# Transformer block chain: feed-forward, depthwise convolution, latent attention and gated mixing

A Trainium2 kernel in Tile, and a series of changes to it. Each change is traced through the code, then its result is given.

The kernel carries two 128-row token tiles through feed-forward, convolution, latent-attention and mixing stages, with weights streamed by DMA into `raw` and split into `whi` and `wlo` pieces so that three matmuls make one product of higher precision. In `conv`, `glu` makes gated columns, `turn` transposes them into `ut`, and `ship` sends a window of `ut` through a DRAM tile into a `shifted` tile that holds four shifted copies. `taps_pe` multiplies these by diagonal weights on TensorE for channel blocks 1 to 7, `taps_dve` does block 0 on VectorE after a first tap on ScalarE, and `squares` adds each block's squares into `total[t]`. `inverse` and `normed` turn that sum into a row scale, and `out_rows` applies the last projection. Semaphores are derived from tile accesses, and a tile waits for a free slot of its tag, granted in code order of first writes.

## The inputs

The reference program's inputs, by name, type and shape:

~~~text
x: float32 [1, 256, 1024]
positions: int32 [1, 256]
ffn_norm1: float32 [2, 1024]
ffn1_w1: float32 [2, 1024, 2816]
ffn1_w3: float32 [2, 1024, 2816]
ffn1_w2: float32 [2, 2816, 1024]
mix_norm: float32 [2, 1024]
ffn_norm2: float32 [2, 1024]
ffn2_w1: float32 [2, 1024, 2816]
ffn2_w3: float32 [2, 1024, 2816]
ffn2_w2: float32 [2, 2816, 1024]
conv_w_pw1: float32 [1, 1024, 2048]
conv_w_dw: float32 [1, 31, 1024]
conv_norm: float32 [1, 1024]
conv_w_pw2: float32 [1, 1024, 1024]
mla_w_a: float32 [1, 1024, 832]
mla_q_norm: float32 [1, 512]
mla_kv_norm: float32 [1, 256]
mla_w_uq: float32 [1, 512, 8, 192]
mla_w_ukv: float32 [1, 256, 8, 256]
mla_w_o: float32 [1, 1024, 1024]
final_norm: float32 [1024]
c_2: float32 [1, 1024]
positions_2: int32 [1, 256]
w_mod_2: float32 [1, 1024, 9216]
b_mod_2: float32 [1, 9216]
norm_ffn1_2: float32 [1, 1024]
w_ffn1_in_2: float32 [1, 1024, 5632]
w_ffn1_out_2: float32 [1, 2816, 1024]
norm_mix_2: float32 [1, 1024]
w_in_2: float32 [1, 1024, 4352]
qn_a_2: float32 [1, 64]
kn_a_2: float32 [1, 64]
sink_a_2: float32 [1, 8]
qn_b_2: float32 [1, 64]
kn_b_2: float32 [1, 64]
lam_q1_2: float32 [1, 64]
lam_k1_2: float32 [1, 64]
lam_q2_2: float32 [1, 64]
lam_k2_2: float32 [1, 64]
subln_b_2: float32 [1, 128]
w_branch_a_2: float32 [1, 512, 1024]
w_branch_b_2: float32 [1, 512, 1024]
w_out_2: float32 [1, 1024, 1024]
norm_ffn2_2: float32 [1, 1024]
w_ffn2_in_2: float32 [1, 1024, 5632]
w_ffn2_out_2: float32 [1, 2816, 1024]
~~~

## The kernel

This version passes the check below. Parts that the changes do not touch are left out, as marked.

~~~python
from contextlib import ExitStack, contextmanager
import numpy as np
import concourse.bass as bass
import concourse.tile as tile
from concourse import mybir
from concourse.masks import make_identity
from concourse._compat import with_exitstack
F32 = mybir.dt.float32
F32R = mybir.dt.float32r
BF16 = mybir.dt.bfloat16
I32 = mybir.dt.int32
AF = mybir.ActivationFunctionType
ALU = mybir.AluOpType
AX = mybir.AxisListType
PSUM = bass.MemoryType.PSUM
P = 128
S = 256
D = 1024
NF = 11
UN = 2048
KW = 31
EPS = 1e-6
LAM0 = 0.8 - 0.6 * 1.0
NEG = -1e30
R_RAW, R_HI, R_LO, R_W2 = 4, 16, 16, 8
class Build:
    def __init__(self, ctx, tc, a):
        self.tc, self.nc, self.a = tc, tc.nc, a
        pool = lambda name, **kw: ctx.enter_context(tc.tile_pool(name=name, bufs=1, **kw))
        self.sb = pool("sb")
        self.ps = pool("ps", space=PSUM)
        self.pinned = False
        self.last = None
        self.n = 0
        self.gtag = "wk"
        self.flip = 0
    def t(self, shape, dt=F32, tag=None, bufs=1, pool=None):
        self.n += 1
        return (pool or self.sb).tile(shape, dt, tag=tag, bufs=bufs, name=f"{tag}_{self.n}")
    def bank(self, shape=(P, 512), tag="wk", dt=F32):
        return self.t(list(shape), dt, tag=tag, bufs=4, pool=self.ps)
    def small(self, w=1):
        return self.t([P, w], tag=f"sm{w}", bufs=8)
    def raw(self, src, w=UN, step=UN):
        r = self.t([P, UN], tag="raw", bufs=R_RAW)
        for i in range(0, w, step):
            s = slice(i, min(i + step, w))
            self.nc.sync.dma_start(out=r[:, s], in_=src[:, s])
        return r
    def unit(self, src, n=512, pool=None):
        r = self.raw(src, 4 * n)
        return [self.piece(r, i, n, pool) for i in range(4)]
    def piece(self, r, i, n=512, pool=None):
        hi = self.t([P, 512], F32R, tag="whi", bufs=R_W2 if pool else R_HI, pool=pool)
        lo = self.t([P, 512], F32R, tag="wlo", bufs=R_W2 if pool else R_LO, pool=pool)
        u = hi[:, :n], lo[:, :n]
        self.split(*u, r[:, i * n : i * n + n])
        return u
    def split(self, hi, lo, src, scale=None):
        nc = self.nc
        if scale is None:
            i = nc.scalar.copy(hi, src)
            j = nc.vector.tensor_tensor(out=lo, in0=src, in1=hi.bitcast(F32), op=ALU.subtract)
        else:
            i = nc.scalar.mul(hi, src, scale)
            j = nc.vector.scalar_tensor_tensor(
                out=lo, in0=src, scalar=scale, in1=hi.bitcast(F32), op0=ALU.mult, op1=ALU.subtract
            )
        self.last = i, j
    @contextmanager
    def in_turn(self):
        with ExitStack() as s:
            for i in self.last:
                s.enter_context(self.tc.issue_after(i.ins))
            yield
    def pin(self, i):
        return self.tc.keep_in_program_order(i) if self.pinned else i
    def matmul(self, *args, **kw):
        return self.pin(self.nc.tensor.matmul(*args, **kw))
    def transpose(self, out, src, ident):
        return self.pin(self.nc.tensor.transpose(out, src, ident))
    def mm3(self, out, a, b, start, stop):
        mm = self.matmul
        mm(out, a[0], b[0], start=start, stop=False)
        mm(out, a[0], b[1], start=False, stop=False)
        mm(out, a[1], b[0], start=False, stop=stop)
    def bcast(self, src, w, tag, bufs=1, pool=None):
        t = self.t([P, w], tag=tag, bufs=bufs, pool=pool)
        self.nc.sync.dma_start(out=t, in_=src.partition_broadcast(P))
        return t
    def rsqrt_mean(self, ssq, n, w=1):
        v = self.small(w)
        self.nc.vector.tensor_scalar(
            out=v, in0=ssq, scalar1=1.0 / n, scalar2=EPS, op0=ALU.mult, op1=ALU.add
        )
        return self.pow_half(v, w)
    def pow_half(self, v, w=1):
        r = self.small(w)
        self.nc.gpsimd.tensor_tensor(
            out=r, in0=v, in1=self.mhalf[:, :1].to_broadcast([P, w]), op=ALU.pow
        )
        return r
    def sum_squares(self, src, n, scale=1.0):
        ssq = self.small()
        junk = self.t([P, 512], tag="junk").bitcast(BF16)
        self.nc.scalar.activation(junk[:, :n], src, AF.Square, scale=scale, accum_out=ssq)
        return ssq
    def rstd(self, src, n, scale=1.0):
        return self.rsqrt_mean(self.sum_squares(src, n, scale), n)
# ... lines 110 to 138 left out
    def xpair(self, t):
        return (
            self.t([P, 8, P], F32R, tag=f"xh{t}"),
            self.t([P, 8, P], F32R, tag=f"xl{t}"),
        )
    def turn_in(self, t, y, gain=None):
        def post():
            self.x[t] = x = self.xpair(t)
            if gain is None:
                return self.transposed(y, 8, *x)
            for split in self.gained(y, x, gain):
                split()
        return post
    def flush(self):
        for post in self.pending:
            post()
        self.pending = []
    def prep(self, t, gain):
        self.rs[t] = self.rstd_row(self.h[t])
        return self.turn_in(t, self.h[t], gain)
    def start(self, units, gain):
        nc, x = self.nc, self.a["x"]
        dma = nc.sync.dma_start
        raw, pieces = [], [[], []]
        for t in range(2):
# ... lines 164 to 166 left out
            raw.append(self.raw(units[t], step=512))
        self.pinned = True
        self.x = [self.xpair(t) for t in range(2)]
        def split(*steps):
            for f in steps:
                with self.in_turn() if self.last else ExitStack():
                    f()
        def piece(i):
            return lambda: pieces[i].append(self.piece(raw[i], len(pieces[i])))
# ... lines 176 to 191 left out
    def warm_pe(self, n):
        ps = self.bank()
        for _ in range(n):
            self.matmul(ps, self.zeros[:, :P], self.zeros, start=True, stop=True)
    def scaled(self, y, src, scale):
        for q in range(2):
            s = slice(q * 512, q * 512 + 512)
            self.nc.vector.tensor_mul(y[:, s], src[:, s], scale[:, s])
    def shifted(self, y, r, shift):
        for q in range(2):
            s = slice(q * 512, q * 512 + 512)
            self.nc.vector.scalar_tensor_tensor(
                out=y[:, s], in0=y[:, s], scalar=r[:, :1], in1=shift[:, s],
                op0=ALU.mult, op1=ALU.add,
            )
    def prep_mod(self, t, scale, shift):
        y = self.t([P, D], tag="y", bufs=2)
        r = self.rstd_row(self.h[t])
        self.scaled(y, self.h[t], scale)
        self.shifted(y, r, shift)
        self.rs[t] = None
        return self.turn_in(t, y)
    def between(self, t, scale, shift):
        nc = self.nc
        y = self.t([P, D], tag="y", bufs=2)
# ... lines 217 to 227 left out
        )
        self.shifted(y, self.pow_half(v), shift)
        r1 = self.rsqrt_mean(s1, D)
        nc.vector.tensor_scalar(
# ... lines 232 to 235 left out
    def cols(self, t, units, n, ps=None, ks=range(8)):
        if ps is None:
            ps = self.bank(tag=self.gtag)
        for k in ks:
            a = tuple(x[:, k, :] for x in self.x[t])
            self.mm3(ps[:, :n], a, units[k // 4][k % 4], k == 0, k == 7)
        return ps
    def rows(self, acc, a, unit, start, stop):
        for nh in range(2):
            for kk in range(2):
                self.mm3(
                    acc[nh], tuple(x[:, kk, :] for x in a), unit[2 * kk + nh],
                    start and kk == 0, stop and kk == 1,
                )
    def ffn(self, w, finish, after, mid=None, slow=False, begun=None):
        nc, tc = self.nc, self.tc
        with tc.tile_pool(name=f"ffn{self.n}", bufs=1) as fp:
# ... lines 253 to 256 left out
            def up(j):
                u[j] = [self.unit(w[3 * j + i]) for i in range(2)]
            def down_in(j):
                w2[j] = self.unit(w[3 * j + 2], pool=fp)
            def load(j):
                up(j)
                down_in(j)
            def gate(j, t, ps):
                sc = 1.0 if self.rs[t] is None else self.rs[t][:, :1]
                sg = self.t([P, 256], tag="sg", bufs=2, pool=fp)
                nc.scalar.activation(sg, ps[:, :256], AF.Silu, scale=sc)
                g[j, t] = self.t([P, 256], tag="gg", bufs=3, pool=fp)
                nc.vector.scalar_tensor_tensor(
                    out=g[j, t], in0=ps[:, 256:], scalar=sc, in1=sg, op0=ALU.mult, op1=ALU.mult
                )
            def gu(j, t):
                gate(j, t, self.cols(t, u[j], 512))
            def turn(j, t):
                hi = self.t([P, 2, P], F32R, tag=f"gh{t}", bufs=2, pool=fp)
                lo = self.t([P, 2, P], F32R, tag=f"gl{t}", bufs=2, pool=fp)
                self.transposed(g[j, t], 2, hi, lo)
                g[j, t] = hi, lo
            def down(j, t):
                self.rows(acc[t], g[j, t], w2[j], j == 0, j == NF - 1)
            if begun:
# ... lines 282 to 284 left out
                with self.in_turn():
                    up(1)
                turn(0, 0)
                gu(1, 0)
                down_in(0)
                turn(0, 1)
                gu(1, 1)
                turn(1, 0)
                down_in(1)
            else:
                load(0)
                load(1)
                gu(0, 0)
                gu(1, 0)
                self.flush()
                turn(0, 0)
                gu(0, 1)
                turn(1, 0)
                gu(1, 1)
                turn(0, 1)
            down(0, 0)
            turn(1, 1)
            down(0, 1)
            self.pinned = False
            for j in range(2, NF - 1):
                load(j)
                gu(j, 0)
                gu(j, 1)
                if mid:
                    mid(j)
                for t in range(2):
                    down(j - 1, t)
                    turn(j, t)
            j = NF - 1
            load(j)
            gu(j, 0)
            down(j - 1, 0)
            turn(j, 0)
            ps = self.cols(1, u[j], 512, ks=range(4))
            down(j, 0)
# ... lines 325 to 327 left out
            down(j - 1, 1)
            turn(j, 1)
            if not slow:
                post()
# ... lines 332 to 336 left out
    def out_rows(self, x, units, finish, after, mid=None):
        acc, done, post = {}, [0, 0], []
        def step(order):
            for c in order:
                if c in "pm":
                    (post[0] if c == "p" else mid)()
                    continue
                t = int(c)
                if t not in acc:
                    acc[t] = [self.bank(tag="acc") for _ in range(2)]
                i = done[t]
                z = tuple(v[:, 2 * i : 2 * i + 2] for v in x[t])
                self.rows(acc[t], z, units[i], i == 0, i == 3)
                done[t] += 1
                if i == 3:
                    finish(t, acc[t])
                    (self.pending if t else post).append(after(t))
        return step
    def add_whole(self, t, acc):
        for nh in range(2):
            s = slice(nh * 512, nh * 512 + 512)
            self.nc.vector.tensor_add(self.h[t][:, s], acc[nh], self.h[t][:, s])
    def add_half(self, t, acc):
        for nh in range(2):
            s = slice(nh * 512, nh * 512 + 512)
            self.nc.vector.scalar_tensor_tensor(
                out=self.h[t][:, s], in0=acc[nh], scalar=0.5, in1=self.h[t][:, s],
                op0=ALU.mult, op1=ALU.add,
            )
# ... lines 366 to 383 left out
    def warm(self, func):
        w = self.small()
        self.nc.scalar.activation(w, self.mhalf, func)
    def gain(self, name):
        g = self.t([P, 8], tag="gcol", bufs=2)
        self.nc.sync.dma_start(out=g, in_=self.a[name])
        return g
    def copy(self, out, src):
        self.flip ^= 1
        if self.flip:
            self.nc.scalar.copy(out, src)
        else:
            self.nc.vector.tensor_copy(out, src)
    def rotary(self):
        nc, a = self.nc, self.a
        pos_i = self.t([P, 4], I32, tag="pos_i")
        for i, name in enumerate(("positions", "positions_2")):
            nc.sync.dma_start(
                out=pos_i[:, 2 * i : 2 * i + 2], in_=a[name][0].rearrange("(t p) -> p t", p=P)
            )
# ... lines 404 to 406 left out
        with self.tc.tile_pool(name="rot", bufs=1) as rp:
# ... lines 408 to 418 left out
            nc.vector.tensor_scalar(out=k, in0=k, scalar1=big, scalar2=None, op0=ALU.subtract)
            c1, c2 = 6.28125, 253.0 / 131072.0
            c3 = 6.283185307179586 - c1 - c2
            src = ang
            for c in (c1, c2, c3):
                nc.vector.scalar_tensor_tensor(
                    out=r, in0=k, scalar=-c, in1=src, op0=ALU.mult, op1=ALU.add
                )
                src = r
            lim = 3.1415925
            nc.vector.tensor_scalar(
                out=r, in0=r, scalar1=lim, scalar2=-lim, op0=ALU.min, op1=ALU.max
            )
            self.sin = self.t([P, 2, 2, 32], tag="sin")
            self.cos = self.t([P, 2, 2, 32], tag="cos")
            nc.scalar.activation(self.sin.rearrange("p a b c -> p (a b c)"), r, AF.Sin)
            nc.vector.scalar_tensor_tensor(
                out=k, in0=r, scalar=-1.0, in1=r, op0=ALU.mult, op1=ALU.max
            )
            nc.vector.tensor_scalar(
                out=k, in0=k, scalar1=-1.0, scalar2=1.5707963267948966, op0=ALU.mult, op1=ALU.add
            )
            nc.scalar.activation(self.cos.rearrange("p a b c -> p (a b c)"), k, AF.Sin)
    def conv(self, after):
        nc, tc, a = self.nc, self.tc, self.a
        with ExitStack() as ctx:
            cp = ctx.enter_context(tc.tile_pool(name="conv", bufs=1))
            T = lambda shape, tag, dt=F32, bufs=1: self.t(shape, dt, tag=tag, bufs=bufs, pool=cp)
            wdw = T([P, KW], "wdw")
            nc.sync.dma_start(out=wdw, in_=a["dw0"])
            gch = T([P, 8], "gch")
            nc.sync.dma_start(out=gch, in_=a["conv_g"])
            ut = T([P, 8, KW + S], "ut")
            nc.gpsimd.memset(ut[:, :, :KW], 0.0)
            vt = [
                self.t([P, D], tag="y", bufs=2).rearrange("p (c n) -> p c n", c=8)
                for _ in range(2)
            ]
            v0 = T([P, S], "v0")
            dram = ctx.enter_context(
                tc.tile_pool(name="convd", bufs=1, space=bass.MemoryType.DRAM)
            )
            span = P + KW
            dg, uq = {}, {}
            def diagonals(c):
                dg[c] = T([P, 8, 4, 32], f"dg{c}")
                nc.sync.dma_start(
                    out=dg[c].rearrange("p s j i -> p (s j i)"), in_=a["dg"][c - 1]
                )
            def ship(j, t):
                d = dram.tile([2, P, span], F32, name=f"shift{j}{t}")
                nc.sync.dma_start(
                    out=d.rearrange("c p m -> p c m"),
                    in_=ut[:, 2 * j : 2 * j + 2, t * P : t * P + span],
                )
                u = T([P, 8, span - 3], "shifted", bufs=3)
                src = d.rearrange("c (g i) m -> i (c g) m", g=4)
                for r in range(4):
                    nc.sync.dma_start(
                        out=u[32 * r : 32 * r + 32], in_=src[:, :, r : r + span - 3]
                    )
                uq[j, t] = u
            def taps_pe(c, t):
                ps = self.bank()
                u = uq[c // 2, t]
                for s in range(8):
                    for g in range(4):
                        self.matmul(
                            ps[32 * g : 32 * g + 32, :P], dg[c][:, s, g, :],
                            u[:, 4 * (c % 2) + g, 4 * s : 4 * s + P], start=s == 0, stop=s == 7,
                        )
                nc.vector.tensor_copy(vt[t][:, c, :], ps[:, :P])
                squares(c, t, ps[:, :P])
            def taps_dve():
                for k in range(KW):
                    src, w = ut[:, 0, k + 1 : k + 1 + S], wdw[:, k : k + 1]
                    if k == 0:
                        nc.scalar.activation(v0, src, AF.Copy, scale=w)
                    else:
                        nc.vector.scalar_tensor_tensor(
                            out=v0, in0=src, scalar=w, in1=v0, op0=ALU.mult, op1=ALU.add
                        )
                for t in range(2):
                    v = v0[:, t * P : t * P + P]
                    nc.scalar.copy(vt[t][:, 0, :], v)
            total = {}
            def squares(c, t, src):
                sq = T([P, P], f"sq{t}", bufs=3)
                nc.scalar.activation(sq, src, AF.Square)
                if t in total:
                    nc.vector.tensor_add(sq, sq, total[t])
                total[t] = sq
            us, un, half = {}, {}, {}
            def load(j):
                un[j] = [self.unit(a["pw1"][2 * j + i]) for i in range(2)]
            def glu(j, t):
                ps = self.cols(t, un[j], 512)
                if t not in half:
                    half[t] = self.small()
                    nc.vector.tensor_scalar(
                        out=half[t], in0=self.rs[t], scalar1=0.5, scalar2=None, op0=ALU.mult
                    )
                r = half[t][:, :1]
                sg = T([P, 256], "sg", bufs=2)
                nc.scalar.activation(sg, ps[:, 256:], AF.Tanh, scale=r)
                us[j, t] = T([P, 256], "u", bufs=4)
                nc.scalar.mul(us[j, t], ps[:, :256], r)
                nc.vector.scalar_tensor_tensor(
                    out=us[j, t], in0=sg, scalar=1.0, in1=us[j, t], op0=ALU.add, op1=ALU.mult
                )
            def turn(j, t):
                pt = self.bank((P, 4, P))
                for c in range(2):
                    self.transpose(pt[:, c, :], us[j, t][:, c * P : c * P + P], self.ident)
                nc.scalar.copy(
                    ut[:, 2 * j : 2 * j + 2, KW + t * P : KW + t * P + P], pt[:, :2, :]
                )
                if t == 0:
                    ship(j, 0)
            load(0)
            load(1)
            glu(0, 0)
            glu(1, 0)
            self.flush()
            turn(0, 0)
            glu(0, 1)
            turn(1, 0)
            glu(1, 1)
            turn(0, 1)
            load(2)
            glu(2, 0)
            turn(1, 1)
            for c in range(1, 8):
                diagonals(c)
            glu(2, 1)
            taps_pe(1, 0)
            turn(2, 0)
            load(3)
            glu(3, 0)
            turn(2, 1)
            taps_pe(2, 0)
            taps_pe(3, 0)
            turn(3, 0)
            glu(3, 1)
            ship(0, 1)
            r, zs = {}, {}
            def inverse(t):
                ps = self.bank(tag="acc")
                self.matmul(ps[:, :1], total[t], self.ones[:, :1], start=True, stop=True)
                r[t] = self.rsqrt_mean(ps[:, :1], D)
            def normed(t):
                rr = T([P, P], "rr", bufs=2)
                nc.vector.tensor_scalar(
                    out=rr, in0=self.ones, scalar1=r[t][:, :1], scalar2=None, op0=ALU.mult
                )
                prb = self.bank(tag="acc")[:, :P]
                self.matmul(prb, rr, self.ident, start=True, stop=True)
                zs[t] = self.xpair(t)
                for c0, c1 in ((0, 2), (2, 4), (4, 8)):
                    n = c1 - c0
                    z = T([P, 4, P], "z", bufs=2)[:, :n]
                    nc.vector.tensor_tensor(
                        out=z, in0=vt[t][:, c0:c1, :],
                        in1=prb.unsqueeze(1).to_broadcast([P, n, P]), op=ALU.mult,
                    )
                    for c in range(c0, c1):
                        nc.scalar.activation(
                            z[:, c - c0, :], z[:, c - c0, :], AF.Silu, scale=gch[:, c : c + 1]
                        )
                    self.split(zs[t][0][:, c0:c1, :], zs[t][1][:, c0:c1, :], z)
            taps_pe(4, 0)
            taps_pe(5, 0)
            turn(3, 1)
            ship(1, 1)
            taps_dve()
            uw = [self.unit(a["pw2"][i]) for i in range(2)]
            taps_pe(6, 0)
            taps_pe(7, 0)
            ship(2, 1)
            squares(0, 0, v0[:, :P])
            taps_pe(1, 1)
            ship(3, 1)
            taps_pe(2, 1)
            inverse(0)
            taps_pe(3, 1)
            taps_pe(4, 1)
            normed(0)
            uw += [self.unit(a["pw2"][i]) for i in range(2, 4)]
            for c in range(5, 8):
                taps_pe(c, 1)
            squares(0, 1, v0[:, P:])
            step = self.out_rows(zs, uw, self.add_whole, after)
            step("0")
            inverse(1)
            step("0")
            normed(1)
            step("0011p11")
    def rope(self, out, x, cc, ss, heads, tmp):
        nc = self.nc
        v = lambda ap: ap.rearrange("p (h f d) -> p h f d", h=heads, f=2)
        bc = lambda tab, i: tab[:, i : i + 1, :].to_broadcast([P, heads, 32])
        for i in range(2):
            nc.vector.tensor_tensor(
                out=v(out)[:, :, i, :], in0=v(x)[:, :, i, :], in1=bc(cc, i), op=ALU.mult
            )
            nc.vector.tensor_tensor(
                out=v(tmp)[:, :, i, :], in0=v(x)[:, :, 1 - i, :], in1=bc(ss, i), op=ALU.mult
            )
        nc.vector.tensor_add(out, out, tmp)
    def to_heads(self, dst, src, t, m):
        pt = self.bank((P, 4, P))
        for i in range(m):
            self.transpose(pt[:, i, :], src[:, i * P : i * P + P], self.ident)
        self.copy(dst[:, :m, t * P : t * P + P], pt[:, :m, :])
    def mla(self, after):
        nc, tc, a = self.nc, self.tc, self.a
        mm = self.matmul
        scale = float((128 + 64) ** -0.5)
        with tc.tile_pool(name="mla", bufs=1) as mp:
            T = lambda shape, tag, dt=F32, bufs=1: self.t(shape, dt, tag=tag, bufs=bufs, pool=mp)
            gq = self.bcast(a["mla_q_norm"][0], 512, "gq", pool=mp)
            gkv = self.bcast(a["mla_kv_norm"][0], 256, "gkv", pool=mp)
            neg = T([1, 64], "neg", BF16)
            nc.gpsimd.memset(neg, NEG)
            early = T([1, P], "early", BF16)
            nc.gpsimd.memset(early[:, :64], 1.0)
            nc.gpsimd.memset(early[:, 64:], 0.0)
            ss = T([P, 2, 2, 32], "ss")
            cc = T([P, 2, 2, 32], "cc")
            for t in range(2):
                for i in range(2):
                    nc.vector.tensor_copy(cc[:, t, i, :], self.cos[:, 0, t, :])
                nc.vector.tensor_scalar(
                    out=ss[:, t, 0, :], in0=self.sin[:, 0, t, :], scalar1=-1.0, scalar2=None,
                    op0=ALU.mult,
                )
                nc.vector.tensor_copy(ss[:, t, 1, :], self.sin[:, 0, t, :])
            cq = (T([P, 4, S], "cqh", F32R), T([P, 4, S], "cql", F32R))
            ckv = (T([P, 2, S], "ckh", F32R), T([P, 2, S], "ckl", F32R))
            krt = T([P, 1, S], "krt")
            self.gtag = "acc"
            ua = [self.unit(a["wa"][i]) for i in range(2)]
            ub = [self.unit(a["wa"][2 + i], 320) for i in range(2)]
            uq = self.unit(a["wq_rope"][0])
            uv = self.unit(a["wkv"][1])
            def latent(t, src, g, n, dst):
                r = self.rs[t][:, :1]
                both = self.small()
# ... lines 667 to 675 left out
            def in_q(t):
                return latent(t, self.cols(t, ua, 512)[:, :512], gq, 512, cq)
            def in_kv(t):
                pb = self.cols(t, ub, 320)
                turn = latent(t, pb[:, :256], gkv, 256, ckv)
                kx = T([P, 64], "kx")
                nc.scalar.mul(kx, pb[:, 256:320], self.rs[t][:, :1])
# ... lines 683 to 686 left out
                def post():
                    turn()
                    self.to_heads(krt, kr, t, 1)
                return post
# ... lines 691 to 734 left out
            knt = T([P, 8, S], "knt")
            uk = self.unit(a["wkv"][0])
            for hd in range(8):
                head_t(knt, hd, lambda k: uk[2 * k + hd // 4], 2, ckv)
                if hd == 3:
                    r1()
            qnt = T([P, 8, S], "qnt")
            un = [self.unit(a["wq_nope"][i]) for i in range(2)]
            pr, pts = {}, {}
            def query(hd):
                head_t(qnt, hd, lambda k: un[hd // 4][k], 4, cq)
            def softmax(hd):
# ... lines 747 to 751 left out
                for t in range(2):
                    n = (t + 1) * P
                    o = ps[:, t * P : t * P + n]
                    qs = slice(t * P, t * P + P)
                    mm(o, qnt[:, hd, qs], knt[:, hd, :n], start=True, stop=False)
                    mm(o, qrt[b0 : b0 + 64, hd // 2, qs], krt[b0 : b0 + 64, 0, :n],
                       start=False, stop=False)
                    mm(o[:, n - 64 :], early, neg, start=False, stop=True)
                    nc.vector.tensor_reduce(
                        out=mx[:, t : t + 1], in_=o, op=ALU.max, axis=AX.X
# ... lines 762 to 781 left out
                pr[hd] = p
            def turn(hd):
                pt = self.bank((P, 4, P))
                for i in range(3):
                    self.transpose(pt[:, i, :], pr[hd][:, i * P : i * P + P], self.ident)
                pts[hd] = T([P, 3, P], "pT", bufs=2)
                self.copy(pts[hd], pt[:, :3, :])
            def values(hd):
                po = self.bank(tag="acc" if hd < 4 else "wk")
                hs = slice(hd * P, hd * P + P)
                mm(po[:, :S], v[0][:, hs], pts[hd][:, :2, :], start=True, stop=False)
                mm(po[:, P:S], v[1][:, hs], pts[hd][:, 2, :], start=False, stop=True)
                for t in range(2):
                    s = slice(t * P, t * P + P)
                    self.split(xs[t][0][:, hd, :], xs[t][1][:, hd, :], po[:, s])
# ... lines 797 to 801 left out
            for hd in range(8):
                softmax(hd)
                if hd >= 2:
                    turn(hd - 2)
                if hd + 2 < 8:
                    query(hd + 2)
# ... lines 808 to 811 left out
                if hd % 2:
                    uo.append(self.unit(a["wo"][hd // 2]))
            turn(6)
            step("0")
            values(6)
            turn(7)
            step("1")
            values(7)
            step("10p11")
            self.gtag = "wk"
    def mod_setup(self, ctx):
        nc, a = self.nc, self.a
        c = self.t([P, 8], tag="c")
        nc.sync.dma_start(out=c, in_=a["c"])
        self.cact = self.t([P, 8], tag="cact")
        nc.scalar.activation(self.cact, c, AF.Silu)
        dram = ctx.enter_context(
            self.tc.tile_pool(name="mods", bufs=1, space=bass.MemoryType.DRAM)
        )
        self.mods = [dram.tile([1, 512], F32, name=f"mod{i}") for i in range(18)]
    def mod_group(self, i):
# ... lines 833 to 851 left out
        ps = self.bank()
        self.matmul(ps, self.onesr, hi, start=True, stop=False)
        self.matmul(ps, self.onesr, lo, start=False, stop=True)
        row = self.t([1, 512], tag="mrow", pool=self.fp)
        nc.sync.dma_start(out=row, in_=a["b_mod_2"][0:1, i * 512 : i * 512 + 512])
        nc.vector.tensor_add(row, ps[:1, :], row)
        if which == 1:
            name = ("norm_ffn1_2", "norm_mix_2", "norm_ffn2_2")[part]
            grow = self.t([P, 512], tag="junk")[:1]
            nc.sync.dma_start(out=grow, in_=a[name][0:1, cols])
            nc.vector.scalar_tensor_tensor(
                out=row, in0=row, scalar=1.0, in1=grow,
                op0=ALU.add, op1=ALU.mult,
            )
        elif which == 2:
            nc.vector.tensor_scalar(
                out=row, in0=row, scalar1=0.5, scalar2=None, op0=ALU.mult
            )
        nc.sync.dma_start(out=self.mods[i], in_=row)
    def mod_load(self, part, which):
        v = self.t([P, D], tag=("msh", "msc", "gain")[which], pool=(self.mp, self.mp, self.sb)[which])
        for half in range(2):
            self.nc.sync.dma_start(
                out=v[:, half * 512 : half * 512 + 512],
                in_=self.mods[6 * part + 2 * which + half][0].partition_broadcast(P),
            )
        return v
    def add_gated(self, t, acc, out=None):
        nc = self.nc
        for nh in range(2):
# ... lines 882 to 885 left out
            if out is not None:
                nc.sync.dma_start(out=out[t * P : t * P + P, s], in_=self.h[t][:, s])
    def mix_setup(self):
        nc, a = self.nc, self.a
        T = lambda shape, tag, dt=F32, bufs=1: self.t(shape, dt, tag=tag, bufs=bufs, pool=self.mp)
# ... lines 891 to 916 left out
        for i, name in enumerate(("lam_q1_2", "lam_k1_2", "lam_q2_2", "lam_k2_2")):
            nc.sync.dma_start(out=lv[:, i, :], in_=a[name][0].partition_broadcast(P))
        lp = lv[:, 4:6, :]
        for i in range(2):
# ... lines 921 to 923 left out
        sink = T([P, 16], "sink")
        nc.sync.dma_start(out=sink, in_=a["sink"].partition_broadcast(P))
        subln = self.bcast(a["subln_b_2"][0], P, "subln", pool=self.mp)
        nc.vector.tensor_scalar(
# ... lines 928 to 930 left out
    def mix(self, after):
        nc, tc, a = self.nc, self.tc, self.a
        mm = self.matmul
        with tc.tile_pool(name="mix", bufs=1) as mp:
            T = lambda shape, tag, dt=F32, bufs=1: self.t(shape, dt, tag=tag, bufs=bufs, pool=mp)
# ... lines 936 to 942 left out
            )
            def inverse_rms(src, w, heads, eighth=False):
                sq = self.t([P, 512], tag="junk")
                nc.scalar.activation(sq[:, :w], src, AF.Square)
                s = self.small(heads)
                nc.vector.tensor_reduce(
                    out=s, in_=sq[:, :w].rearrange("p (h d) -> p h d", h=heads), op=ALU.add,
                    axis=AX.X,
                )
# ... lines 952 to 957 left out
            def rotated(src, w, heads, name, t, dst):
                cc, ss = tabs[name]
                y = self.t([P, D], tag="y", bufs=2)
                self.rope(y[:, :w], src, cc[:, t], ss[:, t], heads, y[:, 512 : 512 + w])
                return lambda: self.to_heads(dst, y[:, :w], t, w // P)
            def normed_keys(src, w, heads, name, t, dst):
                r = inverse_rms(src, w, heads)
                xn = T([P, 2 * 2 * S], "pb", bufs=2)
                nc.vector.tensor_tensor(
                    out=xn[:, :w].rearrange("p (h d) -> p h d", h=heads),
                    in0=src.rearrange("p (h d) -> p h d", h=heads),
                    in1=r.unsqueeze(2).to_broadcast([P, heads, 64]), op=ALU.mult,
                )
                return rotated(xn[:, :w], w, heads, name, t, dst)
            def normed_queries(src, name, t, dst, rq):
                post = rotated(src, 512, 8, name, t, dst)
                nc.vector.tensor_copy(rq[:, t], inverse_rms(src, 512, 8, True))
                return post
            qb, kb, qa = (T([P, 4, S], n) for n in ("qb", "kb", "qa"))
# ... lines 977 to 980 left out
            def win(i, w=512):
                return [self.unit(a["win"][2 * i + k], w) for k in range(2)]
            units = {}
            def load(i, w=512):
                units[i] = win(i, w)
            rqa, rqb = (T([P, 2, 8], n) for n in ("rqa", "rqb"))
            def queries(i, name, dst, rq, t):
                return normed_queries(self.cols(t, units[i], 512), name, t, dst, rq)
            def keys_b(t):
                return normed_keys(self.cols(t, units[1], 512), 512, 8, "kn_b_2", t, kb)
            def values_b(t):
                self.copy(vb[t], self.cols(t, units[2], 512))
            def keys_a(t):
                ps = self.cols(t, units[4], 256)
                self.copy(va[t], ps[:, P : 2 * P])
                return normed_keys(ps[:, :P], P, 2, "kn_a_2", t, ka)
            sig = [T([P, 2 * D], f"sig{t}") for t in range(2)]
            def gates(i, t):
                ps = self.cols(t, units[5 + i], 512)
                nc.scalar.activation(sig[t][:, i * 512 : i * 512 + 512], ps, AF.Tanh, scale=0.5)
            def scores(lhs, rhs, mask=None):
                ps = [self.bank((P, 2, S)) for _ in range(2)]
                mx = self.small(4)
                for t in range(2):
                    for i in range(2):
                        b = slice(64 * i, 64 * i + 64)
                        mm(ps[i][:, t, :], lhs[b, t * P : t * P + P], rhs[b, :],
                           start=True, stop=mask is None)
                    if mask:
                        o = (1 - t) * P
                        for i in range(2):
                            mm(ps[i][:, t, o : o + P], self.identb, mask[t],
                               start=False, stop=True)
                for i in range(2):
                    nc.vector.tensor_reduce(
# ... lines 1016 to 1029 left out
            def by_head(mx):
                return mx.rearrange("p (i t) -> p i t", i=2)
# ... lines 1032 to 1064 left out
            def turn_b(hd):
                pr["b", hd] = turned(pr["b", hd][:, 0])
            def out_b(hd):
                at = pr["b", hd]
                po = self.bank((P, 2, 2, P), tag="acc")
                for t in range(2):
                    for kt in range(2):
                        mm(po[:, 0, t, :], at[:, kt, t, :], vb[kt][:, hd * P : hd * P + P],
                           start=kt == 0, stop=kt == 1)
                self.copy(qb[:, hd].rearrange("p (t d) -> p t d", t=2), po[:, 0])
# ... lines 1075 to 1096 left out
            def turn_a(j):
                pr["a", j] = [turned(pr["a", j][:, i]) for i in range(2)]
            def out_a(j):
                po = self.bank(tag="acc")
                for i in range(2):
                    at = pr["a", j][i]
                    for kt in range(2):
                        mm(po[64 * i : 64 * i + 64, :S], va[kt][:, 64 * i : 64 * i + 64],
                           at[:, kt], start=kt == 0, stop=kt == 1)
                self.copy(qa[:, j], po[:, :S])
            def norm_b(t):
                o = qb[:, :, t * P : t * P + P]
                sq = self.t([P, 512], tag="junk").rearrange("p (h d) -> p h d", h=4)
                nc.scalar.activation(sq, o, AF.Square)
                s = self.small(4)
                nc.vector.tensor_reduce(out=s, in_=sq, op=ALU.add, axis=AX.X)
                r = self.rsqrt_mean(s, P, 4)
                y = self.t([P, D], tag="y", bufs=2)[:, :512]
                yv = y.rearrange("p (h d) -> p h d", h=4)
                nc.vector.tensor_tensor(
                    out=yv, in0=o, in1=r.unsqueeze(2).to_broadcast([P, 4, P]), op=ALU.mult
                )
                nc.vector.tensor_tensor(
                    out=yv, in0=yv, in1=subln.unsqueeze(1).to_broadcast([P, 4, P]), op=ALU.mult
                )
                return lambda: self.transposed(y, 4, xs[t][0][:, 4:8], xs[t][1][:, 4:8])
# ... lines 1123 to 1133 left out
            def branch_in(br):
                return [self.unit(a["wbr"][2 * br + i]) for i in range(2)]
            def split_a(t):
                self.split(xs[t][0][:, :4], xs[t][1][:, :4], qa[:, :, t * P : t * P + P])
            def merge(t):
                nc.vector.tensor_add(sig[t][:, :D], sig[t][:, :D], sig[t][:, D:])
                return lambda: self.transposed(sig[t][:, :D], 8, *m[t])
            xs, m, ubr = {}, {}, {}
            load(0)
            load(1)
            qb0_turn = queries(0, "qn_b_2", qb, rqb, 0)
            self.flush()
# ... lines 1146 to 1149 left out
            qb0_turn()
            load(2)
            values_b(0)
            values_b(1)
            kb1_turn()
            load(3)
            qb1_turn()
            qa0_turn = queries(3, "qn_a_2", qa, rqa, 0)
            load(4, 256)
            soft_b(0)
            qa0_turn()
# ... lines 1161 to 1164 left out
            soft_b(1)
            load(5)
            ka1_turn()
            ka0_turn()
# ... lines 1169 to 1171 left out
            gates(0, 1)
            load(6)
            soft_b(3)
            turn_b(1)
# ... lines 1176 to 1178 left out
            soft_a(0)
            load(7)
            out_b(2)
            out_b(0)
# ... lines 1183 to 1191 left out
            out_a(1)
            load(8)
            nb0_turn = norm_b(0)
            turn_a(2)
# ... lines 1196 to 1211 left out
            ubr[0] = branch_in(0)
            uw = [self.unit(a["wout"][i]) for i in range(4)]
            branch(0, 0, ubr[0])
            mg0_turn = merge(0)
# ... lines 1216 to 1221 left out
            self.gtag = "wk"
            self.out_rows(m, uw, self.add_gated, after, mg1_turn)("00m00111p1")
@with_exitstack
def tile_kernel(ctx, tc, a, out):
# ... lines 1226 to 1228 left out
    def then(gain):
        return lambda t: b.prep(t, gain)
    def mods(first, count, then=None):
        def mid(j):
            if j == 3 and then:
                then()
            if j % 2 == 0 and j // 2 <= count:
                b.mod_group(first + j // 2 - 1)
        return mid
    def modulated(part):
        shift, scale = b.mod_load(part, 0), b.mod_load(part, 1)
        return lambda t: b.prep_mod(t, scale, shift)
    g = b.gain("ffn_norm1_0")
    begun = b.start([a["f0"][i] for i in range(2)], g)
# ... lines 1243 to 1255 left out
    b.mp = ctx.enter_context(tc.tile_pool(name="mod", bufs=1))
    shift, scale = b.mod_load(0, 0), b.mod_load(0, 1)
    b.ffn(a["f3"], b.add_half, lambda t: b.between(t, scale, shift), mods(12, 3), slow=True)
    b.gate = b.mod_load(0, 2)
    b.mix_setup()
    b.ffn(a["f4"], b.add_gated, modulated(1), mods(15, 3), slow=True)
    b.gate = b.mod_load(1, 2)
    b.mix(modulated(2))
    b.gate = b.mod_load(2, 2)
    b.ffn(a["f5"], lambda t, acc: b.add_gated(t, acc, out[0]), lambda t: lambda: None)
def pack_gu(w1, w3):
    u = [w.reshape(2, 4, P, NF, 256) for w in (w1, w3)]
    return np.stack(u, axis=4).transpose(3, 0, 2, 1, 4, 5).reshape(NF, 2, P, UN)
def pack_rows(w):
    k = w.shape[0] // 256
    return w.reshape(k, 2, P, D).transpose(0, 2, 1, 3).reshape(k, P, UN)
def pack_cols(w, n=512):
    k, c = w.shape[0] // 512, w.shape[1] // n
    u = w.reshape(k, 4, P, c, n).transpose(3, 0, 2, 1, 4).reshape(c * k, P, 4 * n)
    return np.pad(u, ((0, 0), (0, 0), (0, UN - 4 * n)))
def pack_ffn(w1, w3, w2):
    return np.concatenate([pack_gu(w1, w3), pack_rows(w2)[:, None]], axis=1).reshape(
        3 * NF, P, UN
    )
def pack(i):
# ... lines 1281 to 1299 left out
    o["pw1"] = pack_cols(w)
    o["pw2"] = pack_rows(i["conv_w_pw2"][0])
    w = i["conv_w_dw"][0]
    o["dw0"] = w[:, :P].T
# ... lines 1304 to 1336 left out
def kernel(**inputs):
    import concourse.bacc as bacc
    from concourse.bass_utils import run_bass_kernel_spmd
    nc = bacc.Bacc("TRN2", target_bir_lowering=False, num_devices=1)
    arrays, a = {}, {}
    for name, value in pack(inputs).items():
        arrays[f"in_{name}_dram"] = value
        a[name] = nc.dram_tensor(
            f"in_{name}_dram", value.shape, mybir.dt.from_np(value.dtype), kind="ExternalInput"
        ).ap()
    out = nc.dram_tensor("out_0_dram", (1, S, D), F32, kind="ExternalOutput").ap()
    with tile.TileContext(nc) as tc:
        tile_kernel(tc, a, out)
    r = run_bass_kernel_spmd(nc, [arrays], core_ids=[0])
    return r.results[0]["out_0_dram"]
~~~

## The check

Each version is built for the chip and then run in the instruction-level simulator with its race detector on. The run must end, and the outputs must be finite and agree with the reference within bounds. A version can fail by a data race (a PSUM bank conflict among them), a semaphore race, a deadlock, NaN or inf, wrong values, a read of memory that it has not written, or a refusal by the build. The simulator fills memory that was never written with NaN and refuses most reads of bytes that still belong to an earlier tile. Tile gives a tile its slot at its first write; tiles of one tag take their slots in the order in which the code first writes them, while other ready work may be reordered; a deadlock over slots is found when the kernel is built.

## Change 1, to the kernel above

~~~diff
--- before.py
+++ after.py
@@ -471,7 +471,7 @@
                     out=d.rearrange("c p m -> p c m"),
                     in_=ut[:, 2 * j : 2 * j + 2, t * P : t * P + span],
                 )
-                u = T([P, 8, span - 3], "shifted", bufs=3)
+                u = T([P, 8, span - 3], "shifted", bufs=4)
                 src = d.rearrange("c (g i) m -> i (c g) m", g=4)
                 for r in range(4):
                     nc.sync.dma_start(
@@ -503,7 +503,7 @@
                     nc.scalar.copy(vt[t][:, 0, :], v)
             total = {}
             def squares(c, t, src):
-                sq = T([P, P], f"sq{t}", bufs=3)
+                sq = T([P, P], f"sq{t}", bufs=2)
                 nc.scalar.activation(sq, src, AF.Square)
                 if t in total:
                     nc.vector.tensor_add(sq, sq, total[t])
@@ -533,8 +533,9 @@
                 nc.scalar.copy(
                     ut[:, 2 * j : 2 * j + 2, KW + t * P : KW + t * P + P], pt[:, :2, :]
                 )
-                if t == 0:
-                    ship(j, 0)
+                if (j, t) != (2, 1):
+                    ship(j, t)
+            self.pinned = True
             load(0)
             load(1)
             glu(0, 0)
@@ -547,20 +548,29 @@
             turn(0, 1)
             load(2)
             glu(2, 0)
-            turn(1, 1)
             for c in range(1, 8):
                 diagonals(c)
             glu(2, 1)
-            taps_pe(1, 0)
             turn(2, 0)
             load(3)
+            taps_dve()
+            taps_pe(1, 0)
+            turn(1, 1)
             glu(3, 0)
             turn(2, 1)
             taps_pe(2, 0)
             taps_pe(3, 0)
             turn(3, 0)
             glu(3, 1)
-            ship(0, 1)
+            taps_pe(1, 1)
+            ship(2, 1)
+            squares(0, 0, v0[:, :P])
+            taps_pe(4, 0)
+            taps_pe(5, 0)
+            turn(3, 1)
+            taps_pe(6, 0)
+            taps_pe(7, 0)
+            uw = [self.unit(a["pw2"][i]) for i in range(2)]
             r, zs = {}, {}
             def inverse(t):
                 ps = self.bank(tag="acc")
@@ -574,12 +584,12 @@
                 prb = self.bank(tag="acc")[:, :P]
                 self.matmul(prb, rr, self.ident, start=True, stop=True)
                 zs[t] = self.xpair(t)
-                for c0, c1 in ((0, 2), (2, 4), (4, 8)):
-                    n = c1 - c0
-                    z = T([P, 4, P], "z", bufs=2)[:, :n]
+                for c0 in range(0, 8, 2):
+                    c1 = c0 + 2
+                    z = T([P, 256], "u", bufs=4).rearrange("p (c n) -> p c n", c=2)
                     nc.vector.tensor_tensor(
                         out=z, in0=vt[t][:, c0:c1, :],
-                        in1=prb.unsqueeze(1).to_broadcast([P, n, P]), op=ALU.mult,
+                        in1=prb.unsqueeze(1).to_broadcast([P, 2, P]), op=ALU.mult,
                     )
                     for c in range(c0, c1):
                         nc.scalar.activation(
~~~

The change reorders the front of `conv`, ships from `turn` except for (2, 1), pins PE order, resizes `shifted` and `sq{t}`, and takes `z` from tag `u`, leaving the calls after `normed` in place. Two things are to be checked: whether the four `shifted` slots come free in time for every `ship`, and whether `total[t]` counts each channel block exactly once before `inverse(t)`.

`shifted` has four slots, filled by (0,0), (1,0), (0,1) and (2,0). `taps_pe(1, 0)` frees (0,0) before `turn(1, 1)` ships. The old tail ships (1,1) and (2,1) once more and (3,1) twice more; each rebinds `uq[j, t]`, so the earlier copies have no reader and are released after their own DMAs. From there at most three tiles with readers to come are held when a `ship` asks, such as (0,1), (2,0) and (3,0) at the first `ship(2, 1)`. Every ship gets a slot.

For t = 0 the new front passes `squares` the blocks 1, 2, 3, 0, 4, 5, 6, 7. The calls left after `normed` then run `taps_pe(4, 0)`, `taps_pe(5, 0)`, `taps_pe(6, 0)`, `taps_pe(7, 0)` and `squares(0, 0, v0[:, :P])` again, and `if t in total:` adds each once more. `inverse(0)` thus sums thirteen blocks and divides by D = 1024, the size of eight. `normed(0)` scales `vt[0]` by too small a factor. Later, `total[1]` also holds nine blocks, since `taps_pe(1, 1)` runs twice. All of this is finite and ordered, so the output is simply wrong.

Verdict: it gives wrong values.

Result: the version gave wrong values.

~~~text
output 0 (1, 256, 1024): relative error 1.060e+00 (under 2e-2 is asked for); farthest at (0, 228, 759): 660.8958129882812 for -369.7438049316406
~~~

## Change 2, to the kernel above

~~~diff
--- before.py
+++ after.py
@@ -471,7 +471,7 @@
                     out=d.rearrange("c p m -> p c m"),
                     in_=ut[:, 2 * j : 2 * j + 2, t * P : t * P + span],
                 )
-                u = T([P, 8, span - 3], "shifted", bufs=3)
+                u = T([P, 8, span - 3], "shifted", bufs=4)
                 src = d.rearrange("c (g i) m -> i (c g) m", g=4)
                 for r in range(4):
                     nc.sync.dma_start(
@@ -503,7 +503,7 @@
                     nc.scalar.copy(vt[t][:, 0, :], v)
             total = {}
             def squares(c, t, src):
-                sq = T([P, P], f"sq{t}", bufs=3)
+                sq = T([P, P], f"sq{t}", bufs=2)
                 nc.scalar.activation(sq, src, AF.Square)
                 if t in total:
                     nc.vector.tensor_add(sq, sq, total[t])
@@ -533,8 +533,9 @@
                 nc.scalar.copy(
                     ut[:, 2 * j : 2 * j + 2, KW + t * P : KW + t * P + P], pt[:, :2, :]
                 )
-                if t == 0:
-                    ship(j, 0)
+                if (j, t) != (2, 1):
+                    ship(j, t)
+            self.pinned = True
             load(0)
             load(1)
             glu(0, 0)
@@ -547,20 +548,29 @@
             turn(0, 1)
             load(2)
             glu(2, 0)
-            turn(1, 1)
             for c in range(1, 8):
                 diagonals(c)
             glu(2, 1)
-            taps_pe(1, 0)
             turn(2, 0)
             load(3)
+            taps_dve()
+            taps_pe(1, 0)
+            turn(1, 1)
             glu(3, 0)
             turn(2, 1)
             taps_pe(2, 0)
             taps_pe(3, 0)
             turn(3, 0)
             glu(3, 1)
-            ship(0, 1)
+            taps_pe(1, 1)
+            ship(2, 1)
+            squares(0, 0, v0[:, :P])
+            taps_pe(4, 0)
+            taps_pe(5, 0)
+            turn(3, 1)
+            taps_pe(6, 0)
+            taps_pe(7, 0)
+            uw = [self.unit(a["pw2"][i]) for i in range(2)]
             r, zs = {}, {}
             def inverse(t):
                 ps = self.bank(tag="acc")
@@ -574,45 +584,35 @@
                 prb = self.bank(tag="acc")[:, :P]
                 self.matmul(prb, rr, self.ident, start=True, stop=True)
                 zs[t] = self.xpair(t)
-                for c0, c1 in ((0, 2), (2, 4), (4, 8)):
-                    n = c1 - c0
-                    z = T([P, 4, P], "z", bufs=2)[:, :n]
+                for c0 in range(0, 8, 2):
+                    c1 = c0 + 2
+                    z = T([P, 256], "u", bufs=4).rearrange("p (c n) -> p c n", c=2)
                     nc.vector.tensor_tensor(
                         out=z, in0=vt[t][:, c0:c1, :],
-                        in1=prb.unsqueeze(1).to_broadcast([P, n, P]), op=ALU.mult,
+                        in1=prb.unsqueeze(1).to_broadcast([P, 2, P]), op=ALU.mult,
                     )
                     for c in range(c0, c1):
                         nc.scalar.activation(
                             z[:, c - c0, :], z[:, c - c0, :], AF.Silu, scale=gch[:, c : c + 1]
                         )
                     self.split(zs[t][0][:, c0:c1, :], zs[t][1][:, c0:c1, :], z)
-            taps_pe(4, 0)
-            taps_pe(5, 0)
-            turn(3, 1)
-            ship(1, 1)
-            taps_dve()
-            uw = [self.unit(a["pw2"][i]) for i in range(2)]
-            taps_pe(6, 0)
-            taps_pe(7, 0)
-            ship(2, 1)
-            squares(0, 0, v0[:, :P])
-            taps_pe(1, 1)
-            ship(3, 1)
             taps_pe(2, 1)
+            taps_pe(3, 1)
             inverse(0)
-            taps_pe(3, 1)
             taps_pe(4, 1)
+            taps_pe(5, 1)
             normed(0)
+            squares(0, 1, v0[:, P:])
             uw += [self.unit(a["pw2"][i]) for i in range(2, 4)]
-            for c in range(5, 8):
+            for c in range(6, 8):
                 taps_pe(c, 1)
-            squares(0, 1, v0[:, P:])
             step = self.out_rows(zs, uw, self.add_whole, after)
             step("0")
             inverse(1)
             step("0")
             normed(1)
             step("0011p11")
+            self.pinned = False
     def rope(self, out, x, cc, ss, heads, tmp):
         nc = self.nc
         v = lambda ap: ap.rearrange("p (h f d) -> p h f d", h=heads, f=2)
~~~

The change pins PE order through `conv`, ships from `turn` except for (2, 1), rearranges the `taps_pe`, `taps_dve` and `squares` calls, resizes `shifted` and `sq{t}`, and takes `z` from tag `u`. Two things are to be checked: whether each `ship` finds a `shifted` slot whose last `taps_pe` precedes its need in the pinned order, and whether `total[t]` holds all eight blocks once before `inverse(t)`.

The four `shifted` slots go first to (0,0), (1,0), (0,1) and (2,0). Each later `ship` stands behind the last reader of one of them: (1,1) behind `taps_pe(1, 0)`, (3,0) behind `taps_pe(3, 0)`, (2,1) behind `taps_pe(1, 1)`, (3,1) behind `taps_pe(5, 0)`. PE order is pinned to code order, so those matmuls never sit behind a reader of a tile that waits for them. The fourth slot costs 4992 bytes per partition; dropping `z` and two `sq{t}` slots returns 4096 + 1024, so the pool does not grow.

For t = 0 `squares` receives 1, 2, 3, 0, 4, 5, 6, 7, all ahead of `inverse(0)`. For t = 1 it receives 1, 2, 3, 4, 5, 0, 6, 7, all ahead of `inverse(1)`. `taps_dve()` fills `v0` after `turn(0, 0)` and `turn(0, 1)` and runs once. Two `sq{t}` slots suffice, because `tensor_add(sq, sq, total[t])` is the old sum's last read. `z` in tag `u` follows `turn(3, 1)`, the last read of `us`.

Verdict: it passes the check.

Result: the version passed the check.

## Change 3, to the kernel above

~~~diff
--- before.py
+++ after.py
@@ -533,8 +533,7 @@
                 nc.scalar.copy(
                     ut[:, 2 * j : 2 * j + 2, KW + t * P : KW + t * P + P], pt[:, :2, :]
                 )
-                if t == 0:
-                    ship(j, 0)
+                ship(j, t)
             load(0)
             load(1)
             glu(0, 0)
~~~

The change makes `turn` in `conv` call `ship(j, t)` for both values of `t`, while the explicit `ship` calls for `t == 1` stay. Two things are to be checked: whether the three `shifted` slots come free for every `ship` in write order, and whether `uq[j, t]` holds complete data for `taps_pe` when the DRAM tile `shift{j}{t}` is made twice.

`turn` now ships (0,1), (1,1), (2,1) and (3,1) early, and the explicit calls ship each again and rebind `uq[j, 1]` before any `taps_pe` of that pair. The early copies have no reader, so each is released after its four DMAs. Of the three slots, (0,0) is freed by `taps_pe(1, 0)` and (1,0) by `taps_pe(3, 0)`, both ahead of `turn(3, 0)`. Then (2,0), (3,0) and the second (0,1) hold all three; `taps_pe(5, 0)` frees one for the early (3,1) and then the second (1,1), `taps_pe(7, 0)` one for (2,1), and `taps_pe(1, 1)` one for (3,1). Every freeing call is written earlier than the ship it serves.

A window for t = 1 covers columns 128 to 286 of `ut`: 31 from `turn(j, 0)` and 128 from `turn(j, 1)`. Both are written before either ship, and each `turn` runs once, so both copies carry the same bytes. The first `shift{j}{t}` tile has one writing and four reading DMAs, all earlier in code, so it is released without waiting on the second. `taps_pe` reads the rebound, complete tile.

Verdict: it passes the check.

Result: the version passed the check.

## Change 4, on top of change 3

~~~diff
--- before.py
+++ after.py
@@ -466,17 +466,15 @@
                     out=dg[c].rearrange("p s j i -> p (s j i)"), in_=a["dg"][c - 1]
                 )
             def ship(j, t):
-                d = dram.tile([2, P, span], F32, name=f"shift{j}{t}")
-                nc.sync.dma_start(
-                    out=d.rearrange("c p m -> p c m"),
-                    in_=ut[:, 2 * j : 2 * j + 2, t * P : t * P + span],
-                )
-                u = T([P, 8, span - 3], "shifted", bufs=3)
-                src = d.rearrange("c (g i) m -> i (c g) m", g=4)
+                d = dram.tile([P, 2, span], F32, name=f"shift{j}{t}")
+                nc.sync.dma_start(out=d, in_=ut[:, 2 * j : 2 * j + 2, t * P : t * P + span])
+                u = T([P, 2, 4, span - 3], "shifted", bufs=3)
                 for r in range(4):
-                    nc.sync.dma_start(
-                        out=u[32 * r : 32 * r + 32], in_=src[:, :, r : r + span - 3]
-                    )
+                    for c in range(2):
+                        nc.sync.dma_start(
+                            out=u[32 * r : 32 * r + 32, c],
+                            in_=d[:, c, r : r + span - 3].rearrange("(g i) m -> i g m", g=4),
+                        )
                 uq[j, t] = u
             def taps_pe(c, t):
                 ps = self.bank()
@@ -485,7 +483,7 @@
                     for g in range(4):
                         self.matmul(
                             ps[32 * g : 32 * g + 32, :P], dg[c][:, s, g, :],
-                            u[:, 4 * (c % 2) + g, 4 * s : 4 * s + P], start=s == 0, stop=s == 7,
+                            u[:, c % 2, g, 4 * s : 4 * s + P], start=s == 0, stop=s == 7,
                         )
                 nc.vector.tensor_copy(vt[t][:, c, :], ps[:, :P])
                 squares(c, t, ps[:, :P])
@@ -544,22 +542,15 @@
             turn(1, 0)
             glu(1, 1)
             turn(0, 1)
-            load(2)
-            glu(2, 0)
-            turn(1, 1)
-            for c in range(1, 8):
-                diagonals(c)
-            glu(2, 1)
-            taps_pe(1, 0)
-            turn(2, 0)
-            load(3)
-            glu(3, 0)
-            turn(2, 1)
-            taps_pe(2, 0)
-            taps_pe(3, 0)
-            turn(3, 0)
-            glu(3, 1)
-            ship(0, 1)
+            for j in (2, 3):
+                load(j)
+                glu(j, 0)
+                if j == 2:
+                    for c in range(1, 8):
+                        diagonals(c)
+                turn(j - 1, 1)
+                glu(j, 1)
+                turn(j, 0)
             r, zs = {}, {}
             def inverse(t):
                 ps = self.bank(tag="acc")
@@ -585,18 +576,15 @@
                             z[:, c - c0, :], z[:, c - c0, :], AF.Silu, scale=gch[:, c : c + 1]
                         )
                     self.split(zs[t][0][:, c0:c1, :], zs[t][1][:, c0:c1, :], z)
-            taps_pe(4, 0)
-            taps_pe(5, 0)
+            taps_pe(1, 0)
+            taps_pe(2, 0)
             turn(3, 1)
-            ship(1, 1)
             taps_dve()
             uw = [self.unit(a["pw2"][i]) for i in range(2)]
-            taps_pe(6, 0)
-            taps_pe(7, 0)
-            ship(2, 1)
+            for c in range(3, 8):
+                taps_pe(c, 0)
             squares(0, 0, v0[:, :P])
             taps_pe(1, 1)
-            ship(3, 1)
             taps_pe(2, 1)
             inverse(0)
             taps_pe(3, 1)
~~~

The change gives the DRAM tile and `shifted` new layouts, folds the `j` = 2 and 3 steps into a loop, moves all `taps_pe` calls after it, and drops the explicit `ship` calls. Two things are to be checked: whether `u[:, c % 2, g]` holds the channels and shifts that `dg[c]` expects, and whether three `shifted` slots and the `wk` banks can be granted in code order without a cycle.

`d` holds `d[p, c, m]`, the same element order as the `ut` slice. The rearrange `"(g i) m -> i g m"` puts channel 32g + i, shifted by r, at `u[32 * r + i, c, g]`. That is what the old index `4 * (c % 2) + g` held, and 4 · 7 + 128 = 156 is the row's length. The layout matches `dg[c]`.

Ships are written (0,0), (1,0), (0,1), (1,1), (2,0), (2,1), (3,0), (3,1) for three slots. `taps_pe(1, 0)` frees (0,0) for (1,1), `taps_pe(3, 0)` frees (1,0) for (2,0), and `taps_pe(5, 0)` frees (2,0) for (2,1). Now (0,1), (1,1) and (2,1) hold all three, and (3,0) waits. Their last readers are `taps_pe(1, 1)`, `taps_pe(3, 1)` and `taps_pe(5, 1)`.

`taps_pe(6, 0)` reads `uq[3, 0]`, and its first matmul is the first write of its `wk` bank. Banks of one tag are first written in code order, so the bank of `taps_pe(1, 1)` comes after it. The (3,0) tile waits for `taps_pe(1, 1)`, which waits behind `taps_pe(6, 0)`, which waits for (3,0). The circle is closed.

Verdict: it deadlocks.

Result: the version deadlocked.

~~~text
DeadlockException: Deadlock detected!
Tile whi_769_3480 (needed by I-3482, InstTensorCopy from kernel.py::62) is waiting for a slot of tag 'whi' of pool 'sb' (bufs=16); all of that tag's slots are held by whi_662_2730, whi_664_2734, whi_666_2738, whi_668_2742, whi_671_2748, whi_673_2752, whi_675_2756, whi_677_2760, whi_709_3133, whi_711_3137, whi_713_3141, whi_715_3145, whi_718_3151, whi_720_3155, whi_722_3159, whi_724_3163.
Tile shifted_654_2598 (needed by I-2599, InstDMACopy from kernel.py::474) is waiting for a slot of tag 'shifted' of pool 'conv' (bufs=3); all of that tag's slots are held by shifted_591_2332, shifted_621_2427, shifted_649_2553.
[cut]
~~~

## Change 5, on top of change 3

~~~diff
--- before.py
+++ after.py
@@ -466,17 +466,15 @@
                     out=dg[c].rearrange("p s j i -> p (s j i)"), in_=a["dg"][c - 1]
                 )
             def ship(j, t):
-                d = dram.tile([2, P, span], F32, name=f"shift{j}{t}")
-                nc.sync.dma_start(
-                    out=d.rearrange("c p m -> p c m"),
-                    in_=ut[:, 2 * j : 2 * j + 2, t * P : t * P + span],
-                )
-                u = T([P, 8, span - 3], "shifted", bufs=3)
-                src = d.rearrange("c (g i) m -> i (c g) m", g=4)
+                d = dram.tile([P, 2, span], F32, name=f"shift{j}{t}")
+                nc.sync.dma_start(out=d, in_=ut[:, 2 * j : 2 * j + 2, t * P : t * P + span])
+                u = T([P, 2, 4, span - 3], "shifted", bufs=3)
                 for r in range(4):
-                    nc.sync.dma_start(
-                        out=u[32 * r : 32 * r + 32], in_=src[:, :, r : r + span - 3]
-                    )
+                    for c in range(2):
+                        nc.sync.dma_start(
+                            out=u[32 * r : 32 * r + 32, c],
+                            in_=d[:, c, r : r + span - 3].rearrange("(g i) m -> i g m", g=4),
+                        )
                 uq[j, t] = u
             def taps_pe(c, t):
                 ps = self.bank()
@@ -485,7 +483,7 @@
                     for g in range(4):
                         self.matmul(
                             ps[32 * g : 32 * g + 32, :P], dg[c][:, s, g, :],
-                            u[:, 4 * (c % 2) + g, 4 * s : 4 * s + P], start=s == 0, stop=s == 7,
+                            u[:, c % 2, g, 4 * s : 4 * s + P], start=s == 0, stop=s == 7,
                         )
                 nc.vector.tensor_copy(vt[t][:, c, :], ps[:, :P])
                 squares(c, t, ps[:, :P])
@@ -544,22 +542,15 @@
             turn(1, 0)
             glu(1, 1)
             turn(0, 1)
-            load(2)
-            glu(2, 0)
-            turn(1, 1)
-            for c in range(1, 8):
-                diagonals(c)
-            glu(2, 1)
-            taps_pe(1, 0)
-            turn(2, 0)
-            load(3)
-            glu(3, 0)
-            turn(2, 1)
-            taps_pe(2, 0)
-            taps_pe(3, 0)
-            turn(3, 0)
-            glu(3, 1)
-            ship(0, 1)
+            for j in (2, 3):
+                load(j)
+                glu(j, 0)
+                if j == 2:
+                    for c in range(1, 8):
+                        diagonals(c)
+                turn(j - 1, 1)
+                glu(j, 1)
+                turn(j, 0)
             r, zs = {}, {}
             def inverse(t):
                 ps = self.bank(tag="acc")
~~~

The change gives the DRAM tile and `shifted` new layouts and replaces the `j` = 2 and 3 sequence with a loop of `load`, `glu`, `diagonals` and `turn`, keeping the calls after `normed`. Two things are to be checked: whether every block of `vt[0]` and its share of `total[0]` is written before `normed(0)` and `inverse(0)`, and whether every `ship` obtains one of the three `shifted` slots.

The replaced sequence held `taps_pe(1, 0)`, `taps_pe(2, 0)` and `taps_pe(3, 0)`; the loop calls only `load`, `glu`, `diagonals` and `turn`. The calls kept after `normed` run blocks 4, 5, 6 and 7 for t = 0, and `taps_dve()` copies block 0. Blocks 1 to 3 of `vt[0]`, a `y` tile, have no writer. `inverse(0)` comes first and sums five blocks of eight, a wrong scale, but every byte it reads was written, so nothing stops there. `normed(0)` then takes its first range, (0, 2), and the `tensor_tensor` with `in0=vt[t][:, c0:c1, :]` reads block 0, written, and block 1, never written. That read is refused.

The slots are no obstacle. (0,0), (1,0) and the early (1,1), (2,1) and (3,1) have no reader and free themselves. (0,1), (2,0) and (3,0) hold the three slots until `taps_pe(5, 0)` frees one for the early (3,1) and then the second (1,1), `taps_pe(7, 0)` one for (2,1), and `taps_pe(1, 1)` one for the last (3,1).

Verdict: it reads memory that it has not written, or goes out of bounds.

Result: the version read memory that it had not written, or went out of bounds.

~~~text
RuntimeError: Attempt to read data for sbuf tensor y_529_2067 (id: 472) accessed memory that's partially uninitialized
~~~

## Change 6, on top of change 3

~~~diff
--- before.py
+++ after.py
@@ -466,17 +466,15 @@
                     out=dg[c].rearrange("p s j i -> p (s j i)"), in_=a["dg"][c - 1]
                 )
             def ship(j, t):
-                d = dram.tile([2, P, span], F32, name=f"shift{j}{t}")
-                nc.sync.dma_start(
-                    out=d.rearrange("c p m -> p c m"),
-                    in_=ut[:, 2 * j : 2 * j + 2, t * P : t * P + span],
-                )
-                u = T([P, 8, span - 3], "shifted", bufs=3)
-                src = d.rearrange("c (g i) m -> i (c g) m", g=4)
+                d = dram.tile([P, 2, span], F32, name=f"shift{j}{t}")
+                nc.sync.dma_start(out=d, in_=ut[:, 2 * j : 2 * j + 2, t * P : t * P + span])
+                u = T([P, 2, 4, span - 3], "shifted", bufs=3)
                 for r in range(4):
-                    nc.sync.dma_start(
-                        out=u[32 * r : 32 * r + 32], in_=src[:, :, r : r + span - 3]
-                    )
+                    for c in range(2):
+                        nc.sync.dma_start(
+                            out=u[32 * r : 32 * r + 32, c],
+                            in_=d[:, c, r : r + span - 3].rearrange("(g i) m -> i g m", g=4),
+                        )
                 uq[j, t] = u
             def taps_pe(c, t):
                 ps = self.bank()
@@ -485,7 +483,7 @@
                     for g in range(4):
                         self.matmul(
                             ps[32 * g : 32 * g + 32, :P], dg[c][:, s, g, :],
-                            u[:, 4 * (c % 2) + g, 4 * s : 4 * s + P], start=s == 0, stop=s == 7,
+                            u[:, c % 2, g, 4 * s : 4 * s + P], start=s == 0, stop=s == 7,
                         )
                 nc.vector.tensor_copy(vt[t][:, c, :], ps[:, :P])
                 squares(c, t, ps[:, :P])
@@ -585,18 +583,15 @@
                             z[:, c - c0, :], z[:, c - c0, :], AF.Silu, scale=gch[:, c : c + 1]
                         )
                     self.split(zs[t][0][:, c0:c1, :], zs[t][1][:, c0:c1, :], z)
-            taps_pe(4, 0)
-            taps_pe(5, 0)
+            taps_pe(1, 0)
+            taps_pe(2, 0)
             turn(3, 1)
-            ship(1, 1)
             taps_dve()
             uw = [self.unit(a["pw2"][i]) for i in range(2)]
-            taps_pe(6, 0)
-            taps_pe(7, 0)
-            ship(2, 1)
+            for c in range(3, 8):
+                taps_pe(c, 0)
             squares(0, 0, v0[:, :P])
             taps_pe(1, 1)
-            ship(3, 1)
             taps_pe(2, 1)
             inverse(0)
             taps_pe(3, 1)
~~~

The change gives the DRAM tile and `shifted` new layouts, and after `normed` calls `taps_pe` on chunks 1 to 7 for `t` = 0 and drops three `ship` calls, leaving the earlier sequence as it was. Two things are to be checked: whether `total[0]` sums each channel block exactly once, and whether each `shifted` slot is released by its last `taps_pe` before a later `ship` needs it.

The earlier sequence still runs `taps_pe(1, 0)`, `taps_pe(2, 0)` and `taps_pe(3, 0)`, and each ends in `squares(c, t, ps[:, :P])`. After `normed`, the new calls run blocks 1 and 2 again, and `for c in range(3, 8):` runs block 3 again with 4 to 7. `squares(0, 0, v0[:, :P])` adds block 0. Nothing in `squares` tests whether a block is already in, so `total[0]` holds eleven blocks, 1 to 3 twice. `inverse(0)` divides that sum by D = 1024, which stands for eight blocks of 128 channels. `r[0]` is too small, and `normed(0)` feeds a shrunken `vt[0]` to Silu. The repeated `vt[0]` writes carry equal values and hide nothing.

The first (0,1) tile has no reader, because `ship(0, 1)` rebinds it, so (1,1) takes its slot. Then (2,0) follows the second `taps_pe(1, 0)`, (2,1) the second `taps_pe(3, 0)`, (3,0) `taps_pe(5, 0)`, the second (0,1) `taps_pe(7, 0)`, and (3,1) `taps_pe(1, 1)`. Each freeing call is written ahead of the waiting tile's first reader, so there is no circle. The kernel ends with wrong values.

Verdict: it gives wrong values.

Result: the version gave wrong values.

~~~text
output 0 (1, 256, 1024): relative error 9.586e-01 (under 2e-2 is asked for); farthest at (0, 228, 759): 705.7280883789062 for -369.74212646484375
~~~
